# A change to a kernel

A Trainium2 kernel in raw Bass. Each change is traced through the code before it is run; then its result is given, and at the end why.

## The inputs

From the reference program:

~~~python
D_MODEL = 1024
BATCH = 1
SEQ = 256
DEPTH = 1
CONV_WIDTH = 512
CONV_K = 31
HGRN_HEADS = 4
HGRN_DK = 128
HGRN_DV = 128
HGRN_KW = HGRN_HEADS * HGRN_DK
HGRN_VW = HGRN_HEADS * HGRN_DV
CHUNK = 64
MEM_LEN = 256
XA_HEADS = 4
XA_HEAD_DIM = D_MODEL // XA_HEADS
N_GROUPS = 4
EXPERTS_PER_GROUP = 8
N_EXPERTS = N_GROUPS * EXPERTS_PER_GROUP
TOP_K = 2
D_FF = 512
EPS = 1e-6
ROUTER_BIAS_SCALE = 0.01
_COLS = (CONV_WIDTH, CONV_WIDTH, HGRN_KW, HGRN_KW, HGRN_VW, HGRN_VW, D_MODEL, D_MODEL)
IN_COLS = sum(_COLS)
SPLITS = [sum(_COLS[:i]) for i in range(1, len(_COLS))]
DEPTH_2 = 2
GRID_W = 64
CTX_LEN = 256
HEAD_DIM = 64
NA_HEADS = D_MODEL // 2 // HEAD_DIM
NA_WIN_ROWS = 8
NA_WIN_COLS = 16
DIFF_HEAD_DIM = 64
DIFF_V_DIM = 2 * DIFF_HEAD_DIM
DIFF_HEADS = D_MODEL // 2 // DIFF_V_DIM
NA_WIDTH = NA_HEADS * HEAD_DIM
DIFF_QK_WIDTH = DIFF_HEADS * 2 * DIFF_HEAD_DIM
DIFF_V_WIDTH = DIFF_HEADS * DIFF_V_DIM
ATTN_OUT_WIDTH = NA_WIDTH + DIFF_V_WIDTH
CONV_WIDTH_2 = 3
def setup_inputs(seed=0):
    out = dict(first_inputs(seed))
    for name, value in second_inputs(seed + 1).items():
        if name != "x":
            out[name + "_2"] = value
    return out
def setup_inputs(seed=0):
    import zlib
    import numpy as np
    out = dict(_drawn_inputs(seed))
    spreads = {}
    factors = {'norm_mix_g': 2.85,
     'conv_ln_b': 13.709,
     'hgrn_onorm_g': 5.743,
     'norm_xa_g': 8.0,
     'norm_mem_g': 3.864,
     'router_group_b': 64.0,
     'router_expert_b': 21.376,
     'na_rpb_2': 4.899,
     'conv_b': 8.0,
     'conv_ln_g': 8.0,
     'norm_ffn_g': 8.0}
    for name, (base, spread) in spreads.items():
        noise = np.random.default_rng([zlib.crc32(name.encode()), seed]).standard_normal(out[name].shape)
        drawn = base * np.exp(spread * noise) if base else spread * noise
        out[name] = jnp.asarray(drawn.astype(out[name].dtype))
    for name, factor in factors.items():
        out[name] = (out[name] * factor).astype(out[name].dtype)
    return out
~~~

## The kernel

This version passes the check below. Parts that the changes do not touch are left out, as marked.

~~~python
from contextlib import ExitStack
import concourse.bass as bass
from concourse import mybir
F32 = mybir.dt.float32
U32 = mybir.dt.uint32
I32 = mybir.dt.int32
F32R = mybir.dt.float32r
ALU = mybir.AluOpType
ACT = mybir.ActivationFunctionType
AX = mybir.AxisListType
P = 128
T = 256
TT = T // P
D = 1024
KC = D // P
# ... lines 16 to 31 left out
NMOD = 9
NAH, HD = 8, 64
DH = 4
GRID = 64
KEYS = 2 * T
EPS = 1e-6
# ... lines 38 to 86 left out
def program(nc, x_in, mem, norm_mix_g, w_in, conv_w, conv_b, conv_ln_g, conv_ln_b, conv_w_out, hgrn_lb_logits,
# ... lines 88 to 93 left out
    with ctx:
        def sb(name, shape, dt=F32):
            return ctx.enter_context(nc.sbuf_tensor(name, shape, dt))
        def sem(name):
            return ctx.enter_context(nc.semaphore(name))
# ... lines 99 to 128 left out
        means = sb("means", [P, 2, P])
        tmp = sb("tmp", [P, 512])
        eps = sb("eps", [P, 1])
# ... lines 132 to 139 left out
        mod = sb("mod", [P, 2, NMOD, 2, KC])
        mod_scale = sb("mod_scale", [P, 8, KC])
        silu_c = sb("silu_c", [P, KC, 32 + 2 * BATCH - 2])
        small = sb("small", [P, 96])
# ... lines 144 to 150 left out
        lo = ctx.enter_context(nc.psum_tensor("lo", [P, 4, 512], F32))
        hi = ctx.enter_context(nc.psum_tensor("hi", [P, 4, 512], F32))
        ident, flip8, rot = mats[:, 0, :], mats[:, 1, :], mats[:, 2, :]
        def part(at, *shape):
            n = 1
            for s in shape:
                n *= s
            v = scratch[:, at:at + n]
            if len(shape) == 1:
                return v
            if len(shape) == 2:
                return v.rearrange("p (a b) -> p a b", a=shape[0])
            return v.rearrange("p (a b c) -> p a b c", a=shape[0], b=shape[1])
# ... lines 164 to 170 left out
        unit_loaded = [sem(f"unit_loaded{s}") for s in range(RING)]
        unit_used = [sem(f"unit_used{s}") for s in range(RING)]
        x_loaded, mem_loaded, ctx_loaded = sem("x_loaded"), sem("mem_loaded"), sem("ctx_loaded")
        mats_loaded, rows_loaded, consts_loaded, bias_loaded = (sem(n + "_loaded") for n in ("mats", "rows", "consts", "bias"))
        gain_loaded, out_stored = sem("gain_loaded"), sem("out_stored")
        dve_chain, act_chain = sem("dve_chain"), sem("act_chain")
        set_up = sem("set_up")
        cols_turned, cols_ready = sem("cols_turned"), sem("cols_ready")
        col_math = sem("col_math")
        norm_sq, norm_std, norm_xn = sem("norm_sq"), sem("norm_std"), sem("norm_xn")
        norm_turned, norm_ready = sem("norm_turned"), sem("norm_ready")
        x_ready = sem("x_ready")
# ... lines 183 to 299 left out
        cg_sig, upad, acc = part(0, CC, T), part(1024, CC, 286), part(2168, CC, T)
        qT, kT, cum = part(3192, CC, T), part(4216, CC, T), part(5240, CC, T)
        eb = [part(6264, CC, T), part(0, CC, T)]
        qk = [part(7288, CC, T), part(1024, CC, T)]
        grT = part(8312, CC, T)
        vtok = side[:, 1, 0:TT * CW].rearrange("p (t n) -> p t n", t=TT)
        gcT, grT2 = part(9336, KC, T), part(11384, KC, T)
        ST = ht[:, 0:CC, 0:T].rearrange("p h (t s) -> p h t s", t=TT)
        S01 = ht[:, CC:CC + 2, 0:T].rearrange("p a (b s) -> p a b s", b=2)
        oN = part(4216, CC, T)
        reset = gate_b[:]
        merged = side[:, 1, :].rearrange("p (c t) -> p c t", c=KC)
        LEVELS = 7
        xq, xk, xv = part(4096, KC, T), part(6144, KC, T), part(0, TT, D)
# ... lines 314 to 319 stand in the diff
        place, chosen, count = part(4608, TT, EXPERTS + 2), part(4736, TT, EXPERTS), part(4800, TT, EXPERTS)
        before_me, numbers = part(13440, P), part(13440 + P, PLACES)
        key, rank, spill, in_order = (part(4352 + EXPERTS * k, EXPERTS) for k in range(4))
        place_by, comb_by, tallied = part(4480, TT, EXPERTS), part(4544, TT, EXPERTS), part(3840, EXPERTS)
        above, taken, masked = part(8192, EXPERTS, EXPERTS), part(9216, EXPERTS, EXPERTS), part(10240, EXPERTS, EXPERTS)
        dn_w, dn_x = part(5120, UNIT), part(9216, KC, T)
        dn_sg, dn_h = part(11264, 4, T), part(12288, 4, T)
# ... lines 327 to 330 left out
        mrow = [(part(13440 + P + PLACES, 2 * T), tmp[:])[turn_of(m) % 2 if m < MOD_LEVELS else m % 2] for m in range(VECTORS)]
        mrow[16] = part(12288, 2 * T)
# ... lines 333 to 336 left out
        qe, qo, kaT, va = part(0, CC, T), part(1024, CC, T), part(2048, CC, KEYS), part(6144, 4, CW)
# ... lines 338 to 340 left out
        ap_, apt = part(12288, 4, KEYS), htpart(3072, 4, T)
        rawq, rtmp = part(12288, CC, T), part(13312, CC, T)
        dO, dsq = (unit_of(U_ATT + 5)[:, 2048 + 1024 * a:3072 + 1024 * a].rearrange("p (h n) -> p h n", h=CC) for a in range(2))
        bias = side[:, :, :].rearrange("p a (h n) -> p (a h) n", n=T)
# ... lines 345 to 348 left out
        xw = part(8192, KC, 2 * T)
        def att_weights(q):
# ... lines 351 to 354 left out
            home = gate_r[:] if q % 3 == 0 else side_r[:, 0, (q - 1) * D:q * D] if q < 3 else hi_r[:, (q % 3 - 1) * D:q % 3 * D]
            return w, home.rearrange("p (k n) -> p k n", k=2 if by_rows else KC), rest
        xT = x[:, :, :].rearrange("p t d -> p (t d)").rearrange("p (c t) -> p c t", c=KC)
# ... lines 358 to 360 left out
        mix_u = sem("mix_u")
        mix_cg, mix_q, mix_f, mix_v, mix_g, mix_gate = (sem("mix_" + n) for n in ("cg", "q", "f", "v", "g", "gate"))
        mix_fk, mix_ln_f, mix_scan, conv_step = (sem(n) for n in ("mix_fk", "mix_ln_f", "mix_scan", "conv_step"))
        rope_loaded = sem("rope_loaded")
        lev_diff, lev_exp, lev_qk, lev_s, lev_kept = (sem("lev_" + n) for n in ("diff", "exp", "qk", "s", "kept"))
        rms_sq, rms_ms, rms_std = (sem("rms_" + n) for n in ("sq", "ms", "std"))
        fm_turned, fm_copied, mix_mm, mix_math, cn_act = (sem(n) for n in ("fm_turned", "fm_copied", "mix_mm", "mix_math", "cn_act"))
        xa_q, xa_k, xa_v, xa_v1 = (sem("xa_" + n) for n in ("q", "k", "v", "v1"))
        sc_s, sc_nm, sc_e, sc_p, sc_t, sc_pt, sc_pv, sc_o = (sem("sc_" + n) for n in ("s", "nm", "e", "p", "t", "pt", "pv", "o"))
        rt_mm, rt_comb, rt_flag, act_in, act_out = (sem(n) for n in ("rt_mm", "rt_comb", "rt_flag", "act_in", "act_out"))
        ex_onehot, ex_weighted, ex_gathered, ex_hg, ex_sgd, ex_hd, ex_turned, ex_hTd, ex_back_turned, ex_back, ex_yd, ex_done = (
            sem("ex_" + n) for n in ("onehot", "weighted", "gathered", "hg", "sg", "h", "turned", "hT", "back_turned", "back", "y", "done"))
        dn_loaded, dn_gu, dn_sgd, dn_hd, dn_down, dn_added = (sem("dn_" + n) for n in ("loaded", "gu", "sg", "h", "down", "added"))
        moe_done, ex_wcol, ex_ylo = sem("moe_done"), sem("ex_wcol"), sem("ex_ylo")
        ex_order = sem("ex_order")
        wcol = small[:, 84:85]
        md_copied, md_turned, md_cols, md_scales = (sem("md_" + n) for n in ("copied", "turned", "cols", "scales"))
# ... lines 378 to 384 stand in the diff
        at_copied, at_rot, at_math = (sem("at_" + n) for n in ("copied", "rot", "math"))
        at_whi, at_wlo, at_wdone, at_xlo, at_half, at_rope, at_mhi, at_mlo = (
            sem("at_" + n) for n in ("whi", "wlo", "wdone", "xlo", "half", "rope", "mhi", "mlo"))
        na_bias = sem("na_bias")
        df_o, df_n = sem("df_o"), sem("df_n")
        cm_half, cm_out, cm_u, cm_tap, cm_v = (sem("cm_" + n) for n in ("half", "out", "u", "tap", "v"))
        def expert_of(w, at, order="e (p k) n -> p (e k) n"):
            return w[0, at].rearrange(order, p=P)
        @block.sync
        def _(sp):
            sp.dma_start(x[:], x_in[0].rearrange("(t p) d -> p t d", p=P)).then_inc(x_loaded, 16)
            for at, v in ((R_C, c_2), (R_MIX, norm_mix_g), (R_XA, norm_xa_g), (R_MEM, norm_mem_g), (R_FFN, norm_ffn_g),
                          (R_CONVB, conv_b), (R_LNG, conv_ln_g), (R_LNB, conv_ln_b)):
                s = v.rearrange("a (c p) -> (a c) p", p=P)
                sp.dma_start(rows[at:at + s.shape[0], 0, :], s).then_inc(rows_loaded, 16)
            sp.dma_start(rows[R_CCTX:R_END, 0, :], c_ctx_2.rearrange("(c p) -> c p", p=P)).then_inc(rows_loaded, 16)
            def load(n, halves):
                if n >= RING:
                    sp.wait_ge(unit_used[n % RING], n // RING)
                for dst, src in halves():
                    sp.dma_start(dst, src).then_inc(unit_loaded[n % RING], 16)
# ... lines 406 to 411 left out
            def mod_units(m):
                for j in range(2):
                    half = mod_w_2[m // NMOD][D // 2 * j:D // 2 * j + D // 2, D * (m % NMOD):D * (m % NMOD) + D]
# ... lines 415 to 501 left out
        def _(pool):
            pool.wait_ge(rows_loaded, 16 * 17)
            for dst, src in ((masks, k_masks), (desc[:, 0:PER_GROUP + 4 * BATCH], k_desc), (moe_gain, norm_ffn_g[0].rearrange("(p c) -> p c", p=P)), (scratch[:, 13440:13440 + P + PLACES], k_rank)):
                pool.dma_start(dst, src).then_inc(consts_loaded, 16)
# ... lines 506 to 515 left out
            for dst, src in ((cos, k_rope[:, 0, :]), (sin, k_rope[:, 1, :])):
                pool.dma_start(dst, src).then_inc(rope_loaded, 16)
            pool.wait_ge(ex_turned, EX_TURNS)
            for dst, src in ((window, k_window), (lam_in, diff_lambda_2[0].partition_broadcast(P))):
                pool.dma_start(dst, src).then_inc(rope_loaded, 16)
            pool.wait_ge(at_wdone, 3)
            pool.wait_ge(at_xlo, 2 * KC)
            for t in range(TT):
                for r in range(2):
                    for a in range(T // GRID):
                        src = bass.AP(rpb_pad.tensor, (7 + a - 2 * t - r) * P, [[1, GRID], [15 * P, NAH], [1, GRID]])
                        pool.dma_start(bias[GRID * r:GRID * r + GRID, t::2, GRID * a:GRID * a + GRID], src).then_inc(bias_loaded, 16)
# ... lines 528 to 530 left out
        def _(act):
# ... lines 532 to 534 left out
            def norm_stats(r, src, turned=0, ready=None, squares=xn, halves=range(TT)):
                if 0 in halves:
                    link(act.activation(small[:, 82:83], eps[:], ACT.Sqrt))
                if turned:
                    act.wait_ge(norm_turned, turned)
                for t in halves:
                    if ready:
                        act.wait_ge(ready[0], TT * ready[1] - TT + t + 1)
                    act.activation(squares[:, t, :], src[:, t, :], ACT.Square, accum_out=ss[:, t:t + 1]).then_inc(norm_sq, 1)
                    act.wait_ge(norm_sq, TT * r + t + 1)
                    act.activation(std[:, t:t + 1], ss[:, t:t + 1], ACT.Sqrt, bias=eps[:], scale=1.0 / D).then_inc(norm_std, 1)
            def norm_out(i, off, scale, shift=None):
                for c in range(4, KC):
                    act.wait_ge(norm_turned, 4 * i + c // 2 + 1)
                    act.activation(ht[:, c, off:off + T] if off is not None else merged[:, c, :], hi[:, c // 2, (c % 2) * T:(c % 2 + 1) * T], ACT.Identity,
                                   scale=scale[:, c:c + 1], bias=shift[:, c:c + 1] if shift is not None else 0.0
                                   ).then_inc(norm_ready, 1)
            act.dma_start(mats[:], k_mats).then_inc(mats_loaded, 16)
            for at, v in ((R_LB, hgrn_lb_logits), (R_ONORM, hgrn_onorm_g), (R_SUBLN, diff_subln_g_2)):
                s = v.rearrange("a (c p) -> (a c) p", p=P)
                act.dma_start(rows[at:at + s.shape[0], 0, :], s).then_inc(rows_loaded, 16)
            act.dma_start(rows[R_NG2:R_C, 0, :], norm_g_2.rearrange("l j (c p) -> (l j c) p", p=P)).then_inc(rows_loaded, 16)
            act.dma_start(rows[0:R2_END, 1, :], conv_w[0].rearrange("j (c p) -> (j c) p", p=P)).then_inc(rows_loaded, 16)
# ... lines 558 to 564 stand in the diff
            act.activation(silu_c[:, :, 2 * BATCH - 2], col(R_C, KC), ACT.Silu).then_inc(col_math, 1)
            act.activation(silu_c[:, :, 2 * BATCH - 1], col(R_CCTX, KC), ACT.Silu).then_inc(col_math, 1)
            act.activation(lbc[:, 0, :], small[:, 0:CC], ACT.Sigmoid).then_inc(col_math, 1)
            norm_out(0, 0, col(R_MIX, KC))
# ... lines 569 to 571 left out
            def mod_cols(m):
                act.wait_ge(md_turned, turn_of(m) + 1)
                at = 2 * KC * first_of(m)
                act.activation(mod[:].rearrange("p l m v c -> p (l m v c)")[:, at:2 * KC * (m + 1)], tbank[m][:, 0:2 * KC * (m + 1) - at], ACT.Copy).then_inc(md_cols, 1)
            for j in range(10):
                if j in (1, 2, 3, 5):
                    src, dst, fun, done = {1: (lo[:, 2:4, :], cg_sig, ACT.Sigmoid, mix_cg), 2: (lo[:, 0:2, :], qT, ACT.Silu, mix_q),
                                           3: (lo[:, 2:4, :], cum, ACT.Sigmoid, mix_f), 5: (lo[:, 2:4, :], grT, ACT.Silu, mix_g)}[j]
                    wait_used(act, u_in(j))
                    act.activation(dst, src, fun).then_inc(done, 1)
# ... lines 582 to 605 left out
            act.activation(eb[1][:, 0, :], hi[:, 1, 0:T], ACT.Sqrt, bias=eps[:], scale=1.0).then_inc(rms_std, 1)
            act.wait_ge(mix_math, 2)
            for c in range(CC):
                act.activation(acc[:, c, :], acc[:, c, :], ACT.Silu, scale=col(R_LNG + c), bias=col(R_LNB + c)).then_inc(cn_act, 1)
# ... lines 610 to 613 left out
            act.activation(eb[0], eb[0], ACT.Exp, scale=-0.5).then_inc(rms_std, 1)
# ... lines 615 to 664 left out
            for h in range(XH):
                act.wait_ge(sc_nm, h + 1)
                for t in range(TT):
                    act.activation(xp[:, h, t, :], hi[:, h, t * T:t * T + T], ACT.Exp, scale=XD ** -0.5,
                                   bias=small[:, 16 + 2 * h + t:17 + 2 * h + t],
                                   accum_out=small[:, 24 + 2 * h + t:25 + 2 * h + t]).then_inc(sc_e, 1)
# ... lines 671 to 686 left out
            act.activation(rstd_c, hi[:, 0, 0:T], ACT.Sqrt, bias=eps[:], scale=P / D).then_inc(rms_std, 1)
            mod_cols(17)
            act.wait_ge(act_in, 1)
            act.activation(part(4200, TT, GROUPS), part(4192, TT, GROUPS), ACT.Exp).then_inc(act_out, 1)
            act.wait_ge(act_in, 2)
            act.activation(small[:, 34:36], small[:, 32:34], ACT.Exp).then_inc(act_out, 1)
# ... lines 693 to 703 left out
            def expert_out(i):
# ... lines 705 to 707 left out
                for h in range(2):
                    act.activation(y_split[:, 0, h * 512:h * 512 + 512], lo[:, 2 + h, :], ACT.Copy, scale=wcol).then_inc(ex_yd, 1)
            def round_piece(q):
# ... lines 711 to 715 left out
                for n, w, k in parts:
                    act.activation(wp[:, q % SLOTS, 0, k:k + w.shape[1], :], w, ACT.Copy).then_inc(piece_hi, 2 // len(parts))
# ... lines 718 to 737 left out
            for i in range(PAIRS):
                if i == 2:
                    act.wait_ge(md_scales, 1)
                    for c in range(KC):
                        act.wait_ge(un_done, c + 1)
                        act.activation(xs[:, c, 0], u0[:, c], ACT.Identity, bias=mod[:, 0, 0, 1, c:c + 1], scale=1.0).then_inc(xn_hi, 1)
# ... lines 744 to 781 left out
            def norm_hi(use, c, shift, dst, src):
                act.wait_ge(un_done, KC * use + c + 1)
                act.activation(dst, src, ACT.Identity, bias=shift[:, c:c + 1], scale=1.0).then_inc(xn_hi, 1)
# ... lines 785 to 798 left out
            def squares(use, d, e):
                n = KC * use + d
                act.wait_ge(ev_done, e + d + 1)
                if n >= 2:
                    act.wait_ge(st_done, n - 1)
                src = cT if use == 0 else xT
                act.activation(sq[:, d % 2], src[:, d], ACT.Square).then_inc(sq_done, 1)
                if d == KC - 2:
# ... lines 807 to 815 stand in the diff
                    if meanwhile:
                        meanwhile(d)
                    if use is not None:
                        squares(use, d, E_FFN[f] + KC * p)
# ... lines 820 to 832 left out
            def normed(use, shift):
                for c in range(KC):
                    norm_hi(use, c, shift, xs[:, c, 0], un[:, c])
# ... lines 836 to 838 left out
            norm_stats(4, x, squares=part(10240, TT, D))
            for tile in range(EARLY_TILES, FTILES):
# ... lines 841 to 844 left out
                if tile == 20:
                    act.wait_ge(fm_turned, 2)
                    act.activation(xT, hi[:, :, :], ACT.Copy).then_inc(fm_copied, 1)
                early_hidden(tile)
                if tile == 20:
                    act.wait_ge(fm_copied, 2)
                    act.activation(un, xT, ACT.Square).then_inc(rms_sq, 1)
                round_next(up_q(0, tile, 1))
            act.wait_ge(rms_ms, 4)
            act.activation(rstd_x, lo[:, 0, 0:T], ACT.Sqrt, bias=eps[:], scale=P / D).then_inc(rms_std, 1)
# ... lines 855 to 891 left out
            act.activation(small[:, 42:44], small[:, 40:42], ACT.Exp).then_inc(act_out, 1)
# ... lines 893 to 900 left out
            def att_exp(i):
                b = 2 * (i % 2)
                act.wait_ge(sc_nm, XH + i + 1)
                for k in range(2):
                    act.activation(ap_[:, b + k, :], hi[:, b + k, :], ACT.Exp, scale=HD ** -0.5,
                                   bias=small[:, 48 + b + k:49 + b + k],
                                   accum_out=small[:, 52 + b + k:53 + b + k]).then_inc(sc_e, 1)
# ... lines 908 to 931 left out
            act.activation(dsq, dsq, ACT.Exp, scale=-0.5).then_inc(rms_std, 1)
# ... lines 933 to 957 left out
            for c in range(KC):
# ... lines 959 to 964 left out
                act.activation(vm[:, c], ub[:, c % 2], ACT.Copy, scale=col(R3_CONV2 + KC + c, 1, 2)).then_inc(cm_tap, 1)
# ... lines 966 to 973 left out
            def output_squares(d):
                if d:
                    act.wait_ge(fm_turned, 2 + d)
                    for t in range(TT):
                        c = (d - 1) // 2 * P
                        act.activation(cT[:, d - 1, t * P:t * P + P], lo[:, 2 * t + (d - 1) % 2, c:c + P], ACT.Square,
                                       accum_out=small[:, KC * t + d - 1:KC * t + d]).then_inc(fin_sq, 1)
# ... lines 981 to 984 left out
            act.activation(std[:], ss[:], ACT.Sqrt, bias=eps[:], scale=1.0 / D).then_inc(rms_std, 1)
        @block.tensor
        def _(pe):
            def mm(dst, lhsT, rhs, start=True, stop=True, **kw):
                return pe.matmul(dst, lhsT, rhs, start=start, stop=stop, **kw)
            def keep_busy(bank, n):
                for _ in range(n):
                    mm(bank[:, 0:3 * P], ident, mats[:].rearrange("p a n -> p (a n)"), skip_group_check=True)
# ... lines 993 to 1011 left out
            def normed(i):
                pe.wait_ge(norm_ready, KC * (i + 1))
# ... lines 1014 to 1026 left out
            def mod_unit(m, j):
# ... lines 1028 to 1032 left out
                for k in range(4):
                    for c in range(2):
                        for h in range(2):
                            g = 2 * h + k % 2
                            ins = mm(mbank[m][32 * g:32 * g + 32, c * T:c * T + T], silu_c[:, 4 * j + k, 2 * BATCH - 2 - 2 * q:2 * BATCH + 30 - 2 * q],
                                     as_rows(n)[:, k, c * 512 + h * T:c * 512 + h * T + T], q + j + c == 0 and k < 2, j == 1 and k >= 2,
                                     tile_position=(0, 32 * g), skip_group_check=True)
# ... lines 1040 to 1255 left out
            def scatter(i):
                for t in range(TT):
                    for h in range(2):
                        for a in range(2):
                            ins = mm(hi[:, 2 * t + h, :], back_r[:, t * P:t * P + P], y_split[:, a, h * 512:h * 512 + 512], i + a == 0, i == EX_TURNS - 1 and a == 1,
                                     skip_group_check=True)
# ... lines 1262 to 1264 left out
            def places(i, e, n, bank, lhsT, rhs, first, last):
                width = P // experts_in(i)
                ins = mm(lo[width * e:width * e + width, bank, :], lhsT[:, width * e:width * e + width], rhs, first, last,
                         tile_position=(0, width * e), skip_group_check=True)
# ... lines 1269 to 1305 left out
            def early_piece(q):
# ... lines 1307 to 1311 left out
                if d is None:
                    if a == 0 and tile % 4 < 2 and u:
                        pe.wait_ge(ev_done, KC * u)
# ... lines 1315 to 1323 left out
                else:
                    pe.wait_ge(h_lo, 4 * u + 4)
                    if d >= 2:
                        pe.wait_ge(ev_done, KC * u + 2 * d - 2)
# ... lines 1328 to 1436 left out
            def step(q, dst, k, n, rhs):
                ins = mm(dst, wp[:, q % SLOTS, 0, k, :], rhs[:, k].rearrange("p a t -> p (a t)"), k == 0, False, skip_group_check=True)
                if k < len(freed(q)):
                    ins.then_inc(unit_used[freed(q)[k] % RING], 1)
                ins = mm(dst[:, 0:T], wp[:, q % SLOTS, 1, k, :], rhs[:, k, 0], False, k == n - 1, skip_group_check=True)
                if k == n - 1:
                    ins.then_inc(piece_done, 1)
            def piece(q, dst, n, rhs):
                pe.wait_ge(piece_lo, 2 * q + 2)
                for k in range(n):
# ... lines 1447 to 1453 stand in the diff
                    for j in range(3):
                        step(q + j, lo[:, j, :], k, KC, xs)
            def up_tile(f, s, use, stats):
# ... lines 1457 to 1463 left out
                else:
                    if s == 1 and stats is not None:
                        pe.wait_ge(sd_done, stats + 1)
                    for a in range(2):
                        if s + a > 1:
                            piece(up_q(f, s, a), lo[:, 2 * (s % 2) + a, :], KC, xs)
            def squared(use, d):
# ... lines 1471 to 1477 stand in the diff
                piece(q + d, hi[:, d % 4, :], n, hs)
                if use is not None and d >= 2:
                    squared(use, d - 2)
            def first_two_downs(f, q, e, n):
                pe.wait_ge(h_lo, FTILES * f + FTILES - 1)
                pe.wait_ge(ev_done, e - 2)
# ... lines 1484 to 1490 left out
            def turn_out(d):
                pe.wait_ge(ev_done, E_FFN[4] + 2 * KC + d + 1)
                if d >= 2:
                    pe.wait_ge(fin_sq, TT * (d - 1))
                for t in range(TT):
                    c = d // 2 * P
                    ins = pe.transpose(lo[:, 2 * t + d % 2, c:c + P], xT[:, d, t * P:t * P + P], ident)
# ... lines 1498 to 1549 left out
            for d in range(KC):
                q = down_q(0, 2, d)
                if d >= 4:
                    pe.wait_ge(ev_done, 4 * KC + d - 3)
# ... lines 1554 to 1566 left out
            def att_step(q, dst, k, tokens):
                _, home, rest = att_weights(q)
                xh, xl = (v[:, k].rearrange("p a t -> p (a t)")[:, 0:tokens] for v in (xs, hs))
                ins = mm(dst, home[:, k, :], xh, k == 0, False, skip_group_check=True)
                if k == 0:
                    att_first(q, ins)
                mm(dst, home[:, k, :], xl, False, False, skip_group_check=True)
                ins = mm(dst, rest[:, k, :], xh, False, k == KC - 1, skip_group_check=True)
# ... lines 1575 to 1582 left out
            def att_values(q, ps):
                pe.wait_ge(at_wlo, q + 1)
                _, home, rest = att_weights(q)
                for t in range(4):
                    for k in range(2):
                        c = q % 4 * 2 + k
                        xh, xl = (v[:, c, t // 2, t % 2 * P:t % 2 * P + P] for v in (xs, hs))
                        ins = mm(ps[:, t, :], xh, home[:, k, :], c == 0, False, skip_group_check=True)
                        if t + k == 0:
                            att_first(q, ins)
                        mm(ps[:, t, :], xl, home[:, k, :], False, False, skip_group_check=True)
                        ins = mm(ps[:, t, :], xh, rest[:, k, :], False, c == KC - 1, skip_group_check=True)
# ... lines 1595 to 1601 stand in the diff
                for q in range(3):
                    att_step(q, lo[:, q, 0:T], k, T)
            att_piece(3, lo[:, 3, 0:T], T)
            for q in range(4, 8):
# ... lines 1606 to 1696 left out
            mm(lo[:, 0, 0:1], ident, zero[:], skip_group_check=True).then_inc(unit_used[(U_ATT + 5) % RING], 1)
# ... lines 1698 to 1709 left out
            pe.wait_ge(sd_done, 5)
# ... lines 1711 to 1721 left out
        def _(dve):
            link = Link(dve, dve_chain)
            tt, ts, stt = dve.tensor_tensor, dve.tensor_scalar, dve.scalar_tensor_tensor
# ... lines 1725 to 1729 left out
            def norm_rows(r, src):
                for t in range(TT):
                    rstd_of(r, t)
                    dst, rows_in = xn[:, t, :], src[:, t, :]
# ... lines 1734 to 1736 left out
            def norm(i, r, src, off, scale, shift=None, meanwhile=None):
                norm_rows(r, src)
                if meanwhile:
                    meanwhile()
                for c in range(4):
# ... lines 1742 to 1744 left out
                    if shift is None:
                        ins = ts(dst, ps, scale[:, c:c + 1], None, ALU.mult)
                    else:
                        ins = ts(dst, ps, scale[:, c:c + 1], shift[:, c:c + 1], ALU.mult, ALU.add)
                    ins.then_inc(norm_ready, 1)
            def residual(n, dst, signal):
                for k in n:
                    wait_used(dve, k)
                for t in range(TT):
# ... lines 1754 to 1759 stand in the diff
            dve.memset(upad[:, :, 0:TAPS - 1], 0.0).then_inc(set_up, 1)
            link(dve.memset(reset, 1.0))
            link(dve.memset(gate_b[:, 0::CHUNK], 0.0))
# ... lines 1763 to 1767 left out
            tt(small[:, 0:CC], col(R_LB, CC), col(R_LB + CC, CC), ALU.subtract).then_inc(cols_ready, 1)
# ... lines 1769 to 1788 left out
            with dve.Fori(1, TAPS) as j:
                for c in range(CC):
                    dve.wait_ge(conv_step, j * CC + (c + 1 - CC))
                    stt(acc[:, c, :], upad[:, c, bass.ds(j, T)], cols[:, 1, bass.ds(j * CC + c, 1)], acc[:, c, :], ALU.mult, ALU.add
# ... lines 1793 to 1855 left out
            stt(oN, oN, col(R_ONORM), grT, ALU.mult, ALU.mult).then_inc(mix_math, 1)
# ... lines 1857 to 1958 left out
            tt(small[:, 32:34].unsqueeze(2), m2, m1, ALU.subtract).then_inc(act_in, 1)
# ... lines 1960 to 2015 left out
            ts(small[:, 81:82], small[:, 80:81], float(PLACES), None, ALU.is_gt).then_inc(rt_flag, 1)
            dve.wait_ge(rt_flag, 1)
            dve.tensor_copy(overflow[:], small[:, 81:82]).then_inc(rt_flag, 1)
# ... lines 2019 to 2038 left out
            for c in range(KC):
                stt(u0[:, c], cT[:, c], mod_scale[:, 0, c:c + 1], rstd_c, ALU.mult, ALU.mult).then_inc(un_done, 1)
# ... lines 2041 to 2064 left out
            def expert_rest(i):
                for h in range(2):
                    dve.wait_ge(ex_yd, 2 * i + h + 1)
                    y_hi, y_lo = (y_split[:, a, h * 512:h * 512 + 512] for a in range(2))
                    stt(y_lo, lo[:, 2 + h, :], wcol, y_hi.bitcast(F32), ALU.mult, ALU.subtract).then_inc(ex_ylo, 1)
# ... lines 2070 to 2088 left out
            def early_added(q, d, bank):
                dve.wait_ge(piece_done, q + 1)
                stt(cT[:, d], bank, mod[:, 0, 2, 1, d:d + 1], cT[:, d], ALU.mult, ALU.add).then_inc(ev_done, 1)
# ... lines 2092 to 2103 left out
            for i in range(PAIRS):
                expert_places(i)
                if i == 2:
                    for c in range(KC):
                        dve.wait_ge(xn_hi, c + 1)
                        stt(xs[:, c, 1], u0[:, c], mod[:, 0, 0, 1, c:c + 1], xs[:, c, 0].bitcast(F32), ALU.add, ALU.subtract).then_inc(xn_lo, 1)
# ... lines 2110 to 2116 left out
            with dve.If(dve.value_load(overflow[0:1, 0:1], min_val=0, max_val=1)):
# ... lines 2118 to 2125 left out
                with dve.Fori(0, EXPERTS) as e:
# ... lines 2127 to 2131 left out
                    for t in range(TT):
                        for h in range(2):
                            xr = x[:, t, h * 512:h * 512 + 512]
                            ins = stt(xr, hi[:, 2 * t + h, :], comb[:, t, bass.ds(e, 1)], xr, ALU.mult, ALU.add)
# ... lines 2136 to 2169 left out
            rest_piece(EARLY_PIECES + 1)
            early_piece(EARLY_PIECES - 1, False)
            def rest_next(q):
# ... lines 2173 to 2186 stand in the diff
                        scaled(un[:, c], src, c, scale, rstd_of_all)
                    if c in meanwhile:
                        rest_piece(meanwhile.index(c))
                    if c:
                        norm_lo(use, c - 1, shift)
# ... lines 2192 to 2210 left out
            def added(q, e, d, dst, g, late):
                dve.wait_ge(piece_done, q + d + 1)
                stt(dst[:, d], hi[:, d % 4, 0:T], g[:, d:d + 1], dst[:, d], ALU.mult, ALU.add).then_inc(ev_half, 1)
                if not late:
                    rest_next(q + d)
                dve.wait_ge(ev_half, e + d + 1 - 5 * KC)
                stt(dst[:, d], hi[:, d % 4, T:2 * T], g[:, d:d + 1], dst[:, d], ALU.mult, ALU.add).then_inc(ev_done, 1)
# ... lines 2218 to 2237 left out
            for t in range(TT):
                stt(x[:, t, :], x[:, t, :], rstd[:, t:t + 1], gate_b[:], ALU.mult, ALU.mult).then_inc(xg_ready, 1)
# ... lines 2240 to 2245 left out
            for d in range(KC):
                if d == 1:
                    dve.wait_ge(rms_std, 4)
                    link(dve.reciprocal(rstd_x, rstd_x))
                early_added(down_q(0, 2, d), d, hi[:, d % 4, 0:T])
                rest_next(down_q(0, 2, d))
                if d:
                    scaled(un[:, d - 1], xT, d - 1, mod_scale[:, 1], rstd_x)
                if d >= 2:
                    norm_lo(1, d - 2, mod[:, 0, 0, 0])
            scaled(un[:, KC - 1], xT, KC - 1, mod_scale[:, 1], rstd_x)
            for c in (KC - 2, KC - 1):
                norm_lo(1, c, mod[:, 0, 0, 0])
            def context_scaled(s):
                if s == 2:
                    inverse(0, rstd_c)
                elif 9 <= s <= 16:
                    scaled(un[:, s - 9], cT, s - 9, mod_scale[:, 3], rstd_c)
# ... lines 2264 to 2266 left out
                w, home, rest = att_weights(q)
                tt(rest, w, home.bitcast(F32), ALU.subtract).then_inc(at_wlo, 1)
            def first_att_lo(d):
# ... lines 2270 to 2279 stand in the diff
            att_lo(3)
            att_lo(4)
            for c in range(KC):
                stt(hs[:, c, 1], un[:, c], mod[:, 0, 3, 1, c:c + 1], xs[:, c, 1].bitcast(F32), ALU.add, ALU.subtract).then_inc(at_xlo, 1)
# ... lines 2284 to 2289 left out
            dve.tensor_reduce(small[:, 40:42], lam_in[:, 0::2, :], AX.X, ALU.add).then_inc(act_in, 1)
# ... lines 2291 to 2297 left out
            tt(bias, bias, window.unsqueeze(1).broadcast_to([P, 2 * NAH, T]), ALU.add).then_inc(na_bias, 1)
# ... lines 2299 to 2301 left out
            lam = small[:, 44:45]
            link(tt(lam, small[:, 42:43], small[:, 43:44], ALU.subtract))
# ... lines 2304 to 2320 left out
            def att_max(i):
# ... lines 2322 to 2324 left out
                ts(small[:, 48 + b:50 + b], small[:, 56 + b:58 + b], -HD ** -0.5, None, ALU.mult).then_inc(sc_nm, 1)
            def att_scale(i):
# ... lines 2327 to 2333 left out
                else:
                    link(ts(ap_[:, b + 1, :], ap_[:, b + 1, :], r[:, 1:2], lam, ALU.mult, ALU.mult))
                    stt(ap_[:, b, :], ap_[:, b, :], r[:, 0:1], ap_[:, b + 1, :], ALU.mult, ALU.subtract).then_inc(sc_p, 2)
# ... lines 2337 to 2363 left out
            stt(mergeT[:, CC:KC, :], dO, subln[:], dsq, ALU.mult, ALU.mult).then_inc(df_n, 1)
            merged_lo(2, slice(3, CC))
            rest_piece(Q_ATTO + 2)
            merged_lo(3, slice(CC, KC))
# ... lines 2368 to 2383 stand in the diff
                tt(hs[:, c, 1], vm[:, c], hs[:, c, 0].bitcast(F32), ALU.subtract).then_inc(xs_lo, 1)
            for c in range(KC):
                i = 3 * c
                dve.wait_ge(cm_half, 2 * c + 1)
# ... lines 2388 to 2399 left out
                link(stt(vm[:, c, 1:T], ub[:, c % 2, 0:T - 1], taps[0], vm[:, c, 1:T], ALU.mult, ALU.add))
                link(stt(vm[:, c, 0:T - 1], ub[:, c % 2, 1:T], taps[2], vm[:, c, 0:T - 1], ALU.mult, ALU.add))
                dve.wait_ge(cm_half, 2 * c + 2)
                tt(sg[:, c % 2], lo[:, (i + 2) % 4, 0:T], sg[:, c % 2], ALU.add).then_inc(cm_out, 1)
                dve.wait_ge(cm_out, i + 3)
                tt(vm[:, c], vm[:, c], sg[:, c % 2], ALU.mult).then_inc(cm_v, 1)
                rest_next(Q_CM + i + 2)
# ... lines 2407 to 2414 stand in the diff
            dve.tensor_reduce(ss[:], small[:, 0:TT * KC].rearrange("p (t d) -> p t d", t=TT), AX.X, ALU.add).then_inc(act_in, 1)
            dve.wait_ge(rms_std, 6)
            link(dve.reciprocal(rstd[:], std[:]))
            dve.wait_ge(gain_loaded, 32)
            for t in range(TT):
                dst, gain = (v.rearrange("p (j b n) -> p b j n", b=2, n=P) for v in (xn[:, t, :], gate_b[:]))
                for b in range(2):
                    ps = lo[:, 2 * t + b, :].rearrange("p (j n) -> p j n", n=P)
                    stt(dst[:, b], ps, rstd[:, t:t + 1], gain[:, b], ALU.mult, ALU.mult).then_inc(out_ready, 1)
# ... lines 2424 to 2484 left out
~~~

## The check

Each version is built for the chip and then run in the instruction-level simulator with its race detector on. The run must end, and the outputs must be finite and agree with the reference within bounds. A version can fail by a data race, a semaphore race, a deadlock, NaN or inf, wrong values, a read of memory that it has not written, or a refusal by the build. The simulator fills memory that was never written with NaN and refuses most reads of bytes that still belong to an earlier tile.

## Change 1, to the kernel above

~~~diff
--- before.py
+++ after.py
@@ -314,6 +314,8 @@
         xp, xpt, xo = part(2048, XH, TT, T), part(12 * D, 2, 2, T), part(4096, KC, T)
         sg, ub, sq = part(12288, 2, T), part(12800, 2, T), part(13312, 2, T)
         rstd_x, rstd_c = part(13824, T), part(14080, T)
+        quarter, eps_q = part(13824, T // 4), small[:, 88:89]
+        rstd_all = hi[:, :, 0:T // 4]
         lg = part(4096, TT, GROUPS + EXPERTS)
         hg, onehot, weighted = part(0, KC, 2 * PLACES), part(1024, TT, 2, PLACES), part(1280, TT, 2, PLACES)
         ex_sg, ex_h, ex_hT, summed = part(1536, FF), tmp[:], part(2048, 4, 2 * PLACES), part(3584, T)
@@ -378,7 +380,7 @@
         ffn_gu, ffn_dn = sem("ffn_gu"), sem("ffn_dn")
         piece_hi, piece_lo, piece_done = (sem("piece_" + n) for n in ("hi", "lo", "done"))
         g_half, g_sum, g_silu, u_sum, h_mul, h_hi, h_lo = (sem(n) for n in ("g_half", "g_sum", "g_silu", "u_sum", "h_mul", "h_hi", "h_lo"))
-        ev_half, ev_done, sq_done, st_done, sd_done, rs_done = (sem(n) for n in ("ev_half", "ev_done", "sq_done", "st_done", "sd_done", "rs_done"))
+        ev_half, ev_done, sq_done, st_done, sd_done, rs_done, rb_done = (sem(n) for n in ("ev_half", "ev_done", "sq_done", "st_done", "sd_done", "rs_done", "rb_done"))
         un_done, xn_hi, xn_lo = sem("un_done"), sem("xn_hi"), sem("xn_lo")
         xg_ready, fin_sq, out_ready = (sem(n) for n in ("xg_ready", "fin_sq", "out_ready"))
         xs_hi, xs_lo, gs_hi, gs_lo, ds_hi, ds_lo = (sem(n) for n in ("xs_hi", "xs_lo", "gs_hi", "gs_lo", "ds_hi", "ds_lo"))
@@ -558,7 +560,7 @@
             act.dma_start(rows[0:R3_CONV2, 2, :], mod_b_2[0].rearrange("(c p) -> c p", p=P)).then_inc(rows_loaded, 16)
             act.dma_start(rows[R3_CONV2:R3_END, 2, :], conv_w_2[0].rearrange("j (c p) -> (j c) p", p=P)).then_inc(rows_loaded, 16)
             act.dma_start(rows[0:R4_END, 3, :], mod_b_2[1].rearrange("(c p) -> c p", p=P)).then_inc(rows_loaded, 16)
-            act.wait_ge(set_up, 5)
+            act.wait_ge(set_up, 6)
             act.wait_ge(x_loaded, 16)
             norm_stats(0, x, 0)
             act.wait_ge(cols_ready, 5)
@@ -807,9 +809,12 @@
                     link(act.activation(small[:, 82:83], eps[:], ACT.Sqrt))
             def deviation(use):
                 act.wait_ge(st_done, KC * (use + 1))
+                if use > 1:
+                    act.wait_ge(rb_done, use - 1)
                 if use:
-                    act.wait_ge(rs_done, use)
-                act.activation(rstd_x if use else rstd_c, lo[:, 3, 0:T], ACT.Sqrt, bias=eps[:], scale=P / D).then_inc(sd_done, 1)
+                    act.activation(quarter, lo[:, 3, 0:T // 4], ACT.Sqrt, bias=eps_q, scale=P / D / (P * P)).then_inc(sd_done, 1)
+                else:
+                    act.activation(rstd_c, lo[:, 3, 0:T], ACT.Sqrt, bias=eps[:], scale=P / D).then_inc(sd_done, 1)
             def downs(f, p, use=None, meanwhile=None):
                 for d in range(KC):
                     round_next(down_q(f, p, d))
@@ -1447,7 +1452,9 @@
                     step(q, dst, k, n, rhs)
             def first_three(q, use):
                 if use != 1:
-                    keep_busy(lo[:, 0], 5)
+                    keep_busy(lo[:, 0], 3)
+                    spread(use)
+                    keep_busy(lo[:, 0], 3)
                 pe.wait_ge(piece_lo, 2 * q + 6)
                 for k in range(KC):
                     pe.wait_ge(xn_lo, KC * use + k + 1)
@@ -1471,7 +1478,19 @@
                 if d == KC - 1:
                     keep_busy(lo[:, 0], 2)
                 pe.wait_ge(sq_done, KC * use + d + 1)
-                mm(lo[:, 3, 0:T], means[:, 1, :], sq[:, d % 2], d == 0, d == KC - 1, skip_group_check=True).then_inc(st_done, 1)
+                if use == 0:
+                    ins = mm(lo[:, 3, 0:T], means[:, 1, :], sq[:, d % 2], d == 0, d == KC - 1, skip_group_check=True)
+                else:
+                    for g in range(4):
+                        ins = mm(lo[32 * g:32 * g + 32, 3, 0:T // 4], means[:, 1, 0:32], sq[:, d % 2, g * T // 4:(g + 1) * T // 4], d == 0, d == KC - 1,
+                                 tile_position=(0, 32 * g), skip_group_check=True)
+                ins.then_inc(st_done, 1)
+            def spread(use):
+                pe.wait_ge(rs_done, use + 1)
+                for g in range(4):
+                    ins = mm(rstd_all[:, g, :], means[32 * g:32 * g + 1, 1, :], quarter[32 * g:32 * g + 1, :],
+                             tile_position=(32 * g, 0), skip_group_check=True)
+                ins.then_inc(rb_done, 1)
             def down(q, e, d, n, use):
                 if e + d >= 4:
                     pe.wait_ge(ev_done, e + d - 3)
@@ -1595,7 +1614,9 @@
                         if q == APIECES - 1 and (t, k) == (1, 1):
                             ins.then_inc(at_half, 1)
                 ins.then_inc(at_wdone, 1)
-            keep_busy(lo[:, 0], 5)
+            keep_busy(lo[:, 0], 3)
+            spread(1)
+            keep_busy(lo[:, 0], 3)
             pe.wait_ge(at_wlo, 3)
             for k in range(KC):
                 pe.wait_ge(at_xlo, k + 1)
@@ -1754,6 +1775,7 @@
                     ps = hi[:, 2 * t:2 * t + 2, :].rearrange("p a n -> p (a n)")
                     tt(dst[:, t, :], ps, dst[:, t, :], ALU.add).then_inc(signal, 1)
             dve.memset(eps[:], EPS).then_inc(set_up, 1)
+            dve.memset(eps_q, EPS / (P * P)).then_inc(set_up, 1)
             dve.memset(means[:, 0, :], 1.0 / CW).then_inc(set_up, 1)
             dve.memset(means[:, 1, :], 1.0 / P).then_inc(set_up, 1)
             dve.memset(silu_c[:], 0.0).then_inc(set_up, 1)
@@ -2173,14 +2195,20 @@
                 if follows(q + 3) and (q >= Q_ATTO or q + 3 < Q_ATTO):
                     rest_piece(q + 3)
             def scaled(dst, src, c, scale, rstd_of_all):
-                stt(dst, src[:, c], scale[:, c:c + 1], rstd_of_all, ALU.mult, ALU.mult).then_inc(un_done, 1)
+                src = src[:, c]
+                if len(rstd_of_all.shape) == 3:
+                    dst, src = (v.rearrange("p (g t) -> p g t", g=4) for v in (dst, src))
+                stt(dst, src, scale[:, c:c + 1], rstd_of_all, ALU.mult, ALU.mult).then_inc(un_done, 1)
             def norm_lo(use, c, shift, src=un):
                 dve.wait_ge(xn_hi, KC * use + c + 1)
                 stt(xs[:, c, 1], src[:, c], shift[:, c:c + 1], xs[:, c, 0].bitcast(F32), ALU.add, ALU.subtract).then_inc(xn_lo, 1)
             def inverse(use, dst):
                 dve.wait_ge(sd_done, use + 1)
                 dve.reciprocal(dst, dst).then_inc(rs_done, 1)
-                dve.wait_ge(rs_done, use + 1)
+                if use:
+                    dve.wait_ge(rb_done, use)
+                else:
+                    dve.wait_ge(rs_done, 1)
             def normed(use, src, scale, shift, rstd_of_all, meanwhile=()):
                 for c in range(KC + 1):
                     if c < KC:
@@ -2270,10 +2298,10 @@
                 if d >= 5:
                     att_lo(d - 5)
             ffn(1, xT, mod[:, 0, 2, 0], first_att_lo, context_scaled)
-            inverse(1, rstd_x)
+            inverse(1, quarter)
             for c in range(KC + 1):
                 if c < KC:
-                    scaled(xw[:, c, 0:T], xT, c, mod_scale[:, 2], rstd_x)
+                    scaled(xw[:, c, 0:T], xT, c, mod_scale[:, 2], rstd_all)
                 if c:
                     dve.wait_ge(xn_hi, 3 * KC + c)
                     stt(hs[:, c - 1, 0], xw[:, c - 1, 0:T], mod[:, 0, 3, 0, c - 1:c], xs[:, c - 1, 0].bitcast(F32), ALU.add, ALU.subtract).then_inc(at_xlo, 1)
@@ -2368,16 +2396,16 @@
             rest_piece(Q_ATTO + 3)
             for d in range(KC):
                 added(Q_ATTO, E_ATTO, d, xT, mod[:, 0, 5, 0], True)
-            inverse(2, rstd_x)
-            normed(2 + 2, xT, mod_scale[:, 4], mod[:, 0, 6, 0], rstd_x)
+            inverse(2, quarter)
+            normed(2 + 2, xT, mod_scale[:, 4], mod[:, 0, 6, 0], rstd_all)
             rest_piece(Q_FFN[2] + 3)
             ffn(2, xT, mod[:, 0, 8, 0])
-            inverse(3, rstd_x)
-            normed(5, xT, mod_scale[:, 5], mod[:, 1, 0, 0], rstd_x)
+            inverse(3, quarter)
+            normed(5, xT, mod_scale[:, 5], mod[:, 1, 0, 0], rstd_all)
             rest_piece(Q_FFN[3] + 3)
             ffn(3, xT, mod[:, 1, 2, 0])
-            inverse(4, rstd_x)
-            normed(6, xT, mod_scale[:, 6], mod[:, 1, 3, 0], rstd_x)
+            inverse(4, quarter)
+            normed(6, xT, mod_scale[:, 6], mod[:, 1, 3, 0], rstd_all)
             rest_piece(Q_CM + 3)
             def cm_hidden_lo(c):
                 dve.wait_ge(xs_hi, 6 + c + 1)
@@ -2407,8 +2435,8 @@
             cm_hidden_lo(KC - 1)
             for d in range(KC):
                 added(Q_CMO, E_CMO, d, xT, mod[:, 1, 5, 0], True)
-            inverse(5, rstd_x)
-            normed(7, xT, mod_scale[:, 7], mod[:, 1, 6, 0], rstd_x)
+            inverse(5, quarter)
+            normed(7, xT, mod_scale[:, 7], mod[:, 1, 6, 0], rstd_all)
             rest_piece(Q_FFN[4] + 3)
             ffn(4, xT, mod[:, 1, 8, 0])
             dve.wait_ge(fin_sq, TT * KC)
~~~

### Trace

**Step 1. Hunks in order.**
- 314: `quarter` = scratch 13824..13888, the first 64 columns of `rstd_x`. `eps_q` = `small[:, 88:89]`. `rstd_all` = `hi[:, :, 0:64]`, four PSUM banks.
- 378: new semaphore `rb_done`.
- 558: the ACT wait on `set_up` goes from 5 to 6.
- 807: `deviation` drops its `rs_done` wait, waits `rb_done` for use > 1, and writes `quarter` for use >= 1.
- 1447: `first_three` runs 3 busy matmuls, `spread(use)`, then 3 more.
- 1471: `squared` for use >= 1 becomes four column-tile matmuls into bank lo 3; `spread` is new.
- 1595: `spread(1)` before attention.
- 1754: memset of `eps_q`.
- 2173: `scaled` takes a 3-D factor; `inverse` waits `rb_done` for use >= 1.
- 2270, 2368, 2407: five `inverse(k, quarter)` calls, with `rstd_all` as the factor.

**Step 2. Arithmetic.** The old factor is 1/sqrt(ps·P/D + EPS), with ps = sum/128 in every partition.

Now group g, partitions 32g..32g+31, holds ps for tokens 64g..64g+63. ACT applies scale `P / D / (P * P)` and bias EPS/16384, so `quarter` = std/128. The reciprocal gives 128·rstd. In `spread`, K = 1: the weight row `means[32g, 1, :]` is 1/128 and the moving row is `quarter[32g, :]`, so the product is rstd on all 128 partitions at `hi[:, g, 0:64]`. `scaled` splits 256 tokens as (g t) with g = 4, so g selects the same 64 tokens. Values and order agree. The factor 1/128 is a power of two and adds no rounding of its own.

**Step 3. Are the column-tile statistics legal?** `lo[32 * g:32 * g + 32, 3, 0:T // 4]` has M = 32, K = 128, N = 64 and position (0, 32g), the row/column starts agreeing with the operands.

All four matmuls go to one bank. Does one `start` at d = 0 wipe another group? The Trainium skill's PSUM page says `first_mm` clears the bank only on the quadrants written, and groups in different quadrants are independent. For d = 0 each quadrant starts its own sum, d = 3 adds, and d = 7 ends. Column tiles may share a bank at the same time.

The `st_done` increment sits on the g = 3 matmul only. The skill's TensorE page says matmuls complete in program order, so the count of one per d still means all four. ACT reads `lo[:, 3, 0:64]` on 128 partitions, all written.

**Step 4. Are the row-tile broadcasts legal?** K = 1 at partition 32g, position (32g, 0), output from partition 0 with 128 columns. The four matmuls are on different row tiles, which the PSUM page warns may not share a bank. `rstd_all[:, g, :]` gives bank g of `hi` to each, so no sharing. The neighbouring `keep_busy(lo[:, 0], 3)` targets another bank again. Each starts with the default `start=True`, so stale bits do not add.

**Step 5. Is `hi` free when `spread` writes it?** Its last readers are the `added` evacuations, `hi[:, d % 4, ...]`. `squares` for d = 7 waits `ev_done` through e+8; then come `sq_done`, `st_done`, `sd_done`, the reciprocal and `rs_done`, for which `spread` waits. All eight evacuations precede the write.

Is it overwritten too soon afterwards? In `first_three`, k = 7 needs `xn_lo` 8·use+8, which DVE gives after `scaled` for c = 7. Those matmuls write lo 0..2, and later downs come after them. In attention, k = 7 waits `at_xlo` 8, which follows `scaled` of c = 7. Closed by the `xn_lo` and `at_xlo` waits.

**Step 6. Counts.** Does `first_three`'s `use` number the same thing as `inverse`'s? Its wait is `xn_lo >= KC * use + k + 1`. In the printed code `norm_lo` serves uses 0 and 1, attention increments `at_xlo` instead, and `normed(2 + 2, ...)` is then the third round on `xn_lo`, so PE use is 2 there, matching `inverse(2)`. `spread(1)` stands at attention, matching `inverse(1)`.

- use 1: `rs_done` 2, `rb_done` 1; DVE waits `rb_done` 1.
- use 3: `rs_done` 4, `rb_done` 3; DVE waits 3.
- use 5: `rs_done` 6, `rb_done` 5; DVE waits 5.

The `first_three` call sites are left out; a call with use 0 would upset this, but the first feed-forward runs through `early_piece`.

**Step 7. Can the chain lock?** PE waits `rs_done`, which needs `sd_done`, which needs all eight `st_done`. Between `spread` and the first `xn_lo` wait in `first_three` stand only `keep_busy` and the `piece_lo` wait. The old code needed the statistics before that `xn_lo` wait too, so every `squared` is already issued ahead. At attention `spread(1)` is followed by `at_wlo` 3 and `at_xlo`; the same holds. ACT's `rb_done >= use - 1` refers to the previous round, long past. No cycle.

**Step 8. Reuse of `quarter`.** ACT at use 3 overwrites it after `rb_done` 2, meaning spread(2) has read it; DVE's reciprocal lies before that.

At use 1 there is no such wait. Do DVE's reads of `rstd_x` for the early round come first? ACT's `norm_hi` waits `un_done` for all eight channels of use 1 before the later feed-forward squares, so those reads are finished. `rtmp` (13312..14336) also covers these bytes in attention. Its writers come after `at_xlo`, hence after DVE passed `rb_done` 1, and end before the output round's `ev_done`. `sq` ends at 13824, just below.

**Step 9. Does the statistics bank survive?** The next round's first `squared` waits for `sq_done`, which ACT raises after its own earlier `deviation`, so the read of lo 3 precedes the overwrite. `up_tile` keeps its `sd_done` wait before lo 3.

**Step 10. `scaled` operands.** in0 is SBUF [128, 4, 64], in1 is PSUM [128, 4, 64] with a 512 step, and the output is SBUF. The skill allows one PSUM tensor input on VectorE. `rstd_c` and `rstd_x` stay 2-D, so the old path is kept for them. PE writes no `hi` bank during these reads, by step 5.

**Step 11. `eps_q` and `set_up`.** The memsets are now eps, eps_q, two means, silu_c and upad: six, matching ACT's new wait. Any other `set_up` wait is in lines left out. Column 88 of `small` is within 96, and no printed line writes it: the printed columns reach 85 at most. Left-out lines could, which stays open.

**Step 12. Forecast.** No fault was followed to a failure. The riskiest new access is PE's write of `hi` in `spread` against DVE's reads on both sides. It is closed by `pe.wait_ge(rs_done, use + 1)` before it, by `rb_done` in `inverse` ahead of `scaled`, and by `xn_lo`/`at_xlo` before reuse. The residual risks are column 88 of `small` and unseen `set_up` waits. The forecast is a pass.

Verdict before the run: it passes the check (chance of passing: 82 in 100).

### Result

The version passed the check. It also gave the right result on a Trainium2 chip.

## Why change 1 passed

A near version failed with a data race:

~~~text
PsumBankConflict: PSUM bank conflict (core 0): PE WRITE(lo) and the earlier PE WRITE(lo) both use PSUM bank 3, partitions 0-31, and nothing orders them: the earlier instruction is PE instruction #5693 and engine PE is only synchronized with PE instructions through #5689. PSUM collision: two Tensor Engine matmuls from different row tiles (stationary operands at SBUF partitions 0 and 32, tiling mode 32x128) write the same PSUM bank quadrant (partitions 0-127 and 0-127) without ordering. The PE array runs different row tiles of one tiling mode concurrently; on trn2 this is NRT error 1004 (PSUM_COLLISION) at 4 or more fp32 columns per matmul and silently wrong sums at 1-2 columns.
[cut]
~~~

From that version to this one:

~~~diff
--- before.py
+++ after.py
@@ -316,5 +316,5 @@
         rstd_x, rstd_c = part(13824, T), part(14080, T)
         quarter, eps_q = part(13824, T // 4), small[:, 88:89]
-        rstd_all = lo[:, 3, T:2 * T]
+        rstd_all = hi[:, :, 0:T // 4]
         lg = part(4096, TT, GROUPS + EXPERTS)
         hg, onehot, weighted = part(0, KC, 2 * PLACES), part(1024, TT, 2, PLACES), part(1280, TT, 2, PLACES)
@@ -1489,5 +1489,5 @@
                 pe.wait_ge(rs_done, use + 1)
                 for g in range(4):
-                    ins = mm(rstd_all[:, g * T // 4:(g + 1) * T // 4], means[32 * g:32 * g + 1, 1, :], quarter[32 * g:32 * g + 1, :],
+                    ins = mm(rstd_all[:, g, :], means[32 * g:32 * g + 1, 1, :], quarter[32 * g:32 * g + 1, :],
                              tile_position=(32 * g, 0), skip_group_check=True)
                 ins.then_inc(rb_done, 1)
@@ -2196,5 +2196,8 @@
                     rest_piece(q + 3)
             def scaled(dst, src, c, scale, rstd_of_all):
-                stt(dst, src[:, c], scale[:, c:c + 1], rstd_of_all, ALU.mult, ALU.mult).then_inc(un_done, 1)
+                src = src[:, c]
+                if len(rstd_of_all.shape) == 3:
+                    dst, src = (v.rearrange("p (g t) -> p g t", g=4) for v in (dst, src))
+                stt(dst, src, scale[:, c:c + 1], rstd_of_all, ALU.mult, ALU.mult).then_inc(un_done, 1)
             def norm_lo(use, c, shift, src=un):
                 dve.wait_ge(xn_hi, KC * use + c + 1)
~~~

The place where this could most easily have broken is `spread`. Its four one-row matmuls take their stationary operands at partitions 0, 32, 64 and 96 (`means[32 * g:32 * g + 1, 1, :]`), so they are four row tiles, each writing all 128 partitions, with nothing ordering them. The rule, from the PSUM page and the message, is that different row tiles may not write one bank's quadrant at the same time.

`rstd_all = hi[:, :, 0:T // 4]` with output `rstd_all[:, g, :]` gives g = 0..3 the banks 0..3 of `hi`, one each.

The near version had `rstd_all = lo[:, 3, T:2 * T]` and wrote `rstd_all[:, g * T // 4:(g + 1) * T // 4]`: disjoint columns, but one bank. The message names two writes of `lo` bank 3 with stationary operands at partitions 0 and 32, tiling mode 32x128, which fits g = 0 and g = 1. Disjoint columns gave no protection.

Moving to four banks makes the factor three-dimensional, hence the `rearrange` in `scaled`. The move to `hi` is kept safe from the earlier `added` reads by `pe.wait_ge(rs_done, use + 1)`, which follows the squares of all eight evacuated channels.

The trace in hindsight. Step 4 decided it: it found the row-tile rule and closed it with "`rstd_all[:, g, :]` gives bank g of `hi` to each". Step 5 closed the reuse of `hi`.

One detail of step 6 is false: `norm_lo` does not serve use 0, since the `stt` under `if i == 2:` raises `xn_lo` for that round itself. The count of rounds on `xn_lo`, and so the match of PE's `use` with `inverse`, is unaffected. Step 6 rests on left-out `first_three` call sites, step 7 on left-out lines around `first_three`, step 8 on the unseen writers of `rtmp`, and step 9 partly on the unseen call sites of `deviation`. Step 11 left open column 88 of `small` and other `set_up` waits; the simulator and chip passes show no harm from either in these runs. The count of six memsets on `set_up` checks: `eps`, `eps_q`, two of `means`, `silu_c`, `upad`.

To carry over. When one matmul is split into row tiles (stationary operands at partitions 0, 32, 64, 96), check that each unordered tile writes its own PSUM bank; disjoint columns of one bank are not enough, while column tiles writing different quadrants may share one.
